# A change to a kernel

A Trainium2 kernel in Tile for eight cores. Each change is traced through the code before it is run; then its result is given, and at the end why.

## The inputs

From the reference program:

~~~python
D_MODEL = 2048
BATCH = 1
SEQ = 512
DEPTH = 2
GRID_W = 64
CTX_LEN = 256
HEAD_DIM = 128
Q_BLOCK = 128
ROPE_BASE = 10000.0
EPS = 1e-6
NEG_INF = -1e30
A_HEADS = 8
A_QK_DIM = 64
A_V_DIM = 128
B_HEADS = 8
B_KV_HEADS = 2
WINDOW = 128
NBAND = (WINDOW + Q_BLOCK - 1) // Q_BLOCK
PAD = NBAND * Q_BLOCK
BAND = (2 * NBAND + 1) * Q_BLOCK
C_HEADS = 8
C_KV_HEADS = 2
D_HEADS = 8
D_Q_RANK = 512
D_KV_RANK = 256
D_NOPE = 128
D_ROPE = 64
D_V = 128
A_Q = A_HEADS * 2 * A_QK_DIM
A_K = A_HEADS * 2 * A_QK_DIM
A_V = A_HEADS * A_V_DIM
A_IN = A_Q + A_K + A_V
B_Q = B_HEADS * HEAD_DIM
B_K = B_KV_HEADS * HEAD_DIM
B_V = B_KV_HEADS * HEAD_DIM
B_IN = B_Q + B_K + B_V
C_Q = C_HEADS * HEAD_DIM
C_K = C_KV_HEADS * HEAD_DIM
C_V = C_KV_HEADS * HEAD_DIM
C_IN = C_Q + C_K + C_V
D_IN = D_Q_RANK + D_KV_RANK + D_ROPE
MIX_WIDTH = A_HEADS * A_V_DIM + B_HEADS * HEAD_DIM
EVEN_IN = A_IN + B_IN + MIX_WIDTH
ODD_IN = C_IN + D_IN + MIX_WIDTH
N_EVEN = (DEPTH + 1) // 2
N_ODD = DEPTH // 2
def setup_float32(seed: int = 0) -> dict:
    key = jax.random.key(0)
    ks = jax.random.split(key, 23)
    n = lambda k, shape, s: jax.random.normal(k, shape, jnp.float32) * s
    gain = lambda k, shape: 1.0 + 0.02 * jax.random.normal(k, shape, jnp.float32)
    return {
        "x": n(ks[0], (BATCH, SEQ, D_MODEL), 1.0),
        "c": n(ks[1], (BATCH, D_MODEL), 1.0),
        "ctx": n(ks[2], (BATCH, CTX_LEN, D_MODEL), 1.0),
        "c_ctx": n(ks[3], (D_MODEL,), 1.0),
        "w_mod": n(ks[4], (DEPTH, D_MODEL, 3 * D_MODEL), 0.5 * D_MODEL ** -0.5),
        "b_mod": n(ks[5], (DEPTH, 3 * D_MODEL), 0.01),
        "norm_g": gain(ks[6], (DEPTH, D_MODEL)),
        "w_o": n(ks[7], (DEPTH, MIX_WIDTH, D_MODEL), MIX_WIDTH ** -0.5),
        "final_g": gain(ks[8], (D_MODEL,)),
        "e_w_in": n(ks[9], (N_EVEN, D_MODEL, EVEN_IN), D_MODEL ** -0.5),
        "a_lam_q1": n(ks[10], (N_EVEN, A_QK_DIM), 0.1),
        "a_lam_k1": n(ks[11], (N_EVEN, A_QK_DIM), 0.1),
        "a_lam_q2": n(ks[12], (N_EVEN, A_QK_DIM), 0.1),
        "a_lam_k2": n(ks[13], (N_EVEN, A_QK_DIM), 0.1),
        "a_sub_g": gain(ks[14], (N_EVEN, A_V_DIM)),
        "b_sink": n(ks[15], (N_EVEN, B_HEADS), 1.0),
        "o_w_in": n(ks[16], (N_ODD, D_MODEL, ODD_IN), D_MODEL ** -0.5),
        "c_q_g": gain(ks[17], (N_ODD, HEAD_DIM)),
        "c_k_g": gain(ks[18], (N_ODD, HEAD_DIM)),
        "d_q_a_g": gain(ks[19], (N_ODD, D_Q_RANK)),
        "d_kv_a_g": gain(ks[20], (N_ODD, D_KV_RANK)),
        "d_w_q_b": n(ks[21], (N_ODD, D_Q_RANK, D_HEADS * (D_NOPE + D_ROPE)), D_Q_RANK ** -0.5),
        "d_w_kv_b": n(ks[22], (N_ODD, D_KV_RANK, D_HEADS * (D_NOPE + D_V)), D_KV_RANK ** -0.5),
    }
def setup_float32(seed=0):
    import zlib
    import numpy as np
    out = dict(_drawn_inputs(seed))
    spreads = {}
    factors = {'b_mod': 8.0,
     'norm_g': 8.0,
     'final_g': 23.87,
     'a_lam_q1': 8.0,
     'a_lam_k1': 3.508,
     'a_lam_q2': 200.0,
     'a_lam_k2': 3.92,
     'a_sub_g': 8.0,
     'b_sink': 8.0,
     'c_q_g': 8.0,
     'c_k_g': 8.0,
     'd_q_a_g': 8.0,
     'd_kv_a_g': 8.0,
     'd_w_q_b': 5.155}
    for name, (base, spread) in spreads.items():
        noise = np.random.default_rng([zlib.crc32(name.encode()), seed]).standard_normal(out[name].shape)
        drawn = base * np.exp(spread * noise) if base else spread * noise
        out[name] = __import__('jax').numpy.asarray(drawn.astype(out[name].dtype))
    for name, factor in factors.items():
        out[name] = (out[name] * factor).astype(out[name].dtype)
    return out
def setup_inputs():
    return {k: jnp.asarray(v).astype(jnp.bfloat16) for k, v in setup_float32(0).items()}
~~~

## The kernel

This version passes the check below. Parts that the changes do not touch are left out, as marked.

~~~python
import math
import ml_dtypes
import numpy as np
import concourse.tile as tile
from concourse import bass, mybir
F32 = mybir.dt.float32
BF = mybir.dt.bfloat16
HF = mybir.dt.float16
ACT = mybir.ActivationFunctionType
ALU = mybir.AluOpType
AX = mybir.AxisListType
EPS = 1e-6
GROUPS = [list(range(8))]
MASKED = -1e30
def input_shard_spec():
    cores = ("core_a", "core_b", "hbm")
    return {
        "x": (None, None, cores),
        "ctx": (None, None, cores),
        "w_o": (None, None, cores),
        "norm_g": (None, cores),
        "final_g": (cores,),
    }
def _bc(a, d, n):
    shape = list(a.shape)
    shape[d] = n
    return a.broadcast_to(shape)
def _angles(dim):
    rows = 512 // 64
    row = np.repeat(np.arange(rows), 64).astype(np.float32)
    col = np.tile(np.arange(64), rows).astype(np.float32)
    n = dim // 4
    inv = (np.float32(10000.0) ** (-np.arange(n, dtype=np.float32) / np.float32(n))).astype(np.float32)
    ang = np.concatenate([row[:, None] * inv[None], col[:, None] * inv[None]], axis=-1)
    return np.cos(ang).astype(np.float32), np.sin(ang).astype(np.float32)
def _tables():
    c64, s64 = _angles(64)
    c128, s128 = _angles(128)
    full = np.concatenate([c64, s64, c128, s128], axis=1)
    own = np.zeros((8, 96, 192), np.float32)
    for r in range(8):
        own[r, :64] = full[64 * r:64 * r + 64]
        own[r, 64:, 0:32] = 1.0
        own[r, 64:, 64:128] = 1.0
    tT = np.zeros((128, 4, 512), np.float32)
    p = np.arange(128)
    tT[:, 0], tT[:, 1] = c64.T[p % 32], s64.T[p % 32]
    tT[:, 2], tT[:, 3] = c128.T[p % 64], s128.T[p % 64]
    perm = np.zeros((128, 2, 128), np.float32)
    for i, h in enumerate((32, 64)):
        for m in range(128):
            if (m // h) % 2 == 0:
                perm[m + h, i, m] = -1.0
            else:
                perm[m - h, i, m] = 1.0
    return tT, perm, own.reshape(8 * 96, 192)
def kernel(tc, ins, outs):
    nc = tc.nc
    out = outs[0]
    psp = nc.sync.partition_id()
    pdve = nc.vector.partition_id()
    tT, perm_np, own = _tables()
    bf = ml_dtypes.bfloat16
    full_d = nc.inline_tensor(tT.reshape(128, 2048), "rope_full")
    perm_d = nc.inline_tensor(perm_np.reshape(128, 256), "rope_perm")
    own_d = nc.inline_tensor(own, "rope_own")
    ident_d = nc.inline_tensor(np.eye(128, dtype=np.float32).astype(bf), "ident")
    q = np.arange(128)[:, None]
    k = np.arange(128)[None, :]
    masks = np.stack([np.where(k >= q, 0.0, MASKED), np.where(k <= q, 0.0, MASKED)], 1).astype(np.float32)
    mask_d = nc.inline_tensor(masks.reshape(128, 256).astype(bf), "band")
    oc = np.zeros((98, 96), np.float32)
    oc[:96] = np.eye(96)
    oc[96, :64] = 1.0
    oc[97, 64:] = 1.0
    oc_d = nc.inline_tensor(oc, "own_const")
    from contextlib import ExitStack
    with ExitStack() as es:
        cp = es.enter_context(tc.sbuf_pool(name="const", bufs=1))
        wp = es.enter_context(tc.sbuf_pool(name="weights", bufs=1))
        ap = es.enter_context(tc.sbuf_pool(name="act", bufs=1))
        tp = es.enter_context(tc.sbuf_pool(name="tmp", bufs=2))
        sp = es.enter_context(tc.sbuf_pool(name="small", bufs=3))
        ppj = es.enter_context(tc.psum_pool(name="ppj", bufs=1))
        psc = es.enter_context(tc.psum_pool(name="psc", bufs=2))
        ptp = es.enter_context(tc.psum_pool(name="ptp", bufs=1))
        po = es.enter_context(tc.psum_pool(name="po", bufs=1))
        def scores():
            return psc.tile([128, 1024], F32, name="sc")
        def pj():
            return ppj.tile([128, 1024], F32, name="pj")
        def tps(dt=HF):
            return ptp.tile([128, 1024], dt, name="tps")
        def ops():
            return po.tile([128, 512], F32, name="ops")
        def kslices(dst, src):
            nc.sync.dma_start(out=dst, in_=src.rearrange("(k p) n -> p k n", p=128))
        class Filler:
            def __init__(self, gens=()):
                self.gens = list(gens)
                self.post = []
            def add(self, *gens):
                self.gens.extend(gens)
            def later(self, n, fn):
                self.post.append([n, fn])
            def tick(self):
                for p in list(self.post):
                    p[0] -= 1
                    if p[0] <= 0:
                        self.post.remove(p)
                        p[1]()
            def run(self, n):
                for _ in range(n):
                    while self.gens:
                        try:
                            next(self.gens[0])
                            break
                        except StopIteration:
                            self.gens.pop(0)
                    self.tick()
            def drain(self):
                while self.gens or self.post:
                    self.run(1)
        cvec = cp.tile([128, 2, 16], BF, name="cvec")
        nc.scalar.dma_start(out=cvec[:, 0, :], in_=ins["c"][0].rearrange("(p k) -> p k", k=16))
        nc.scalar.dma_start(out=cvec[:, 1, :], in_=ins["c_ctx"][:].rearrange("(p k) -> p k", k=16))
        identb = cp.tile([128, 128], BF, name="identb")
        nc.scalar.dma_start(out=identb[:], in_=ident_d[:])
        vrow = ap.tile([100, 128], BF, name="kvs")
        nc.scalar.dma_start(out=vrow[0:96, :], in_=ins["b_mod"][:].rearrange("l (t p) -> (l t) p", p=128))
        nc.scalar.dma_start(out=vrow[96:100, :], in_=ins["norm_g"][:].rearrange("l (t p) -> (l t) p", p=128))
        def load_wm(name, parts):
            t = wp.tile([128, 16, len(parts), 256], BF, name=name)
            for i, (l, sec) in enumerate(parts):
                nc.sync.dma_start(
                    out=t[:, :, i, :],
                    in_=ins["w_mod"][l][:, bass.ds(psp * 256 + 2048 * sec, 256)].rearrange("(p k) n -> p k n", k=16))
            return t
        xnat = ap.tile([128, 6, 256], BF, name="xnat")
        nc.sync.dma_start(out=xnat[:, 0:4, :], in_=ins["x"][0].rearrange("(t p) n -> p t n", p=128))
        nc.sync.dma_start(out=xnat[:, 4:6, :], in_=ins["ctx"][0].rearrange("(t p) n -> p t n", p=128))
        wmA = [load_wm("t1", [(0, 0)]), load_wm("t6", [(0, 1)])]
        w0 = ins["e_w_in"][0]
        W0a = wp.tile([128, 16, 4, 128], BF, name="t4")
        def load_a(s):
            kslices(W0a[:, :, s, :], w0[:, bass.ds(psp * 128 + 1024 * s, 128)])
        load_a(2)
        load_a(0)
        ident = cp.tile([128, 128], HF, name="ident")
        nc.vector.tensor_copy(ident[:], identb[:])
        identf = cp.tile([128, 128], F32, name="identf")
        nc.vector.tensor_copy(identf[:], identb[:])
        onesb = cp.tile([128, 1], HF, name="onesb")
        nc.vector.memset(onesb[:], 1.0)
        onesf = cp.tile([128, 128], F32, name="onesf")
        nc.vector.memset(onesf[:], 1.0)
        mhalf = cp.tile([128, 8], F32, name="mhalf")
        nc.vector.memset(mhalf[:], -0.5)
        def rsqrt(dst, src):
            n = src.shape[1]
            nc.gpsimd.tensor_tensor(out=dst, in0=src, in1=mhalf[0:src.shape[0], 0:n], op=ALU.pow)
        def block(outs_, n, stream=None):
            return tc.collective(replica_groups=GROUPS, shared_outs=outs_, sems=n, stream=stream)
        def bcast(cc, i, dst, src, pat="R p f -> S p R f"):
            inc = cc.remote_dma_broadcast_einops(dst, src, remote_sem=cc.sems[i], repeat=pat)
            cc.wait_inc(cc.sems[i], inc, acquire=[dst])
        def allgather(dst, src, stream=None):
            with block([dst], 1, stream) as cc:
                bcast(cc, 0, dst, src)
        cth = cp.tile([128, 2, 16], F32, name="cth")
        nc.scalar.activation(cth[:], cvec[:], ACT.Tanh, scale=0.5)
        nc.vector.tensor_scalar(cth[:], cth[:], 0.5, 0.5, op0=ALU.mult, op1=ALU.add)
        nc.vector.tensor_tensor(out=cth[:], in0=cth[:], in1=cvec[:], op=ALU.mult)
        cs = cp.tile([128, 16, 2, 2], HF, name="cs")
        nc.vector.tensor_copy(cs[:, :, 0, :].rearrange("p k v -> p v k"), cth[:])
        nc.vector.tensor_tensor(out=cs[:, :, 1, :].rearrange("p k v -> p v k"), in0=cth[:],
                                in1=cs[:, :, 0, :].rearrange("p k v -> p v k"), op=ALU.subtract)
        vT = cp.tile([128, 100], F32, name="vT")
        bm = cp.tile([128, 6, 2], F32, name="bm")
        def load_vT():
            t_ = tps(BF)
            nc.tensor.transpose(t_[:, 0:100], vrow[:], identb[0:100, 0:100])
            nc.vector.tensor_copy(vT[:], t_[:, 0:100])
            nc.vector.tensor_copy(bm[:], vT[:, 0:96].rearrange("p (a j) -> p a j", j=16)[:, :, bass.ds(pdve * 2, 2)])
        modT = cp.tile([128, 12, 2], F32, name="modT")
        def mod_mm(ps, c0, wm, i, t):
            for k in range(16):
                nc.tensor.matmul(ps[:, c0:c0 + 4], lhsT=wm[:, k, i, 128 * t:128 * t + 128],
                                 rhs=cs[:, k].rearrange("p h v -> p (h v)"), start=(k == 0), stop=(k == 15))
        def mod_fin(ps, c0, j):
            m = sp.tile([128, 4], F32, name="mod_s")
            nc.vector.tensor_copy(m[:], ps[:, c0:c0 + 4])
            nc.vector.scalar_tensor_tensor(out=modT[:, j, :], in0=m[:, 0:2], scalar=bm[:, (j // 6) * 3 + j % 3, (j // 3) % 2:(j // 3) % 2 + 1], in1=m[:, 2:4],
                                           op0=ALU.add, op1=ALU.add)
        acol = cp.tile([128, 2, 2, 2], F32, name="acol")
        def mod_cols(l, t):
            nc.vector.tensor_scalar(acol[:, l, t, :], modT[:, l * 6 + t * 3 + 1, :], 1.0,
                                    vT[:, 96 + 2 * l + t:97 + 2 * l + t], op0=ALU.add, op1=ALU.mult)
        xT = ap.tile([128, 2, 768], F32, name="xT")
        sq = ap.tile([128, 2, 768], HF, name="sq")
        for t in range(2):
            t_ = tps(BF)
            for j in range(6):
                nc.tensor.transpose(t_[:, 128 * j:128 * j + 128], xnat[:, j, 128 * t:128 * t + 128], identb[:])
            nc.vector.tensor_copy(xT[:, t, :], t_[:, 0:768])
            nc.scalar.activation(sq[:, t, :], t_[:, 0:768], ACT.Square, scale=0.0625)
        def stats_send(cc, i, got, n):
            ps = scores()
            for d0 in range(0, n, 512):
                d1 = min(n, d0 + 512)
                for t in range(2):
                    nc.tensor.matmul(ps[0:1, d0:d1], lhsT=onesb[:], rhs=sq[:, t, d0:d1], start=(t == 0), stop=(t == 1))
            row = tp.tile([1, 768], F32, name="gth", bufs=1)
            nc.scalar.copy(row[:, 0:n], ps[0:1, 0:n])
            bcast(cc, i, got[:, 0:n], row[:, 0:n], "R v f -> S (R v) f")
        def stats_got():
            return tp.tile([8, 768], F32, name="rowg", bufs=1)
        def stats_rstd(got, n):
            ps = ops()
            for j in range(n // 128):
                nc.tensor.matmul(ps[:, j:j + 1], lhsT=got[:, 128 * j:128 * j + 128], rhs=onesf[0:8, 0:1],
                                 start=True, stop=True)
            m = sp.tile([128, 8], F32, name="rs_m")
            nc.vector.tensor_scalar(m[:, 0:n // 128], ps[:, 0:n // 128], 256.0 / 2048, EPS, op0=ALU.mult, op1=ALU.add)
            r = sp.tile([128, 8], F32, name="rs_r")
            rsqrt(r[:, 0:n // 128], m[:, 0:n // 128])
            return r
        rb = ap.tile([128, 768], F32, name="rb")
        oc = cp.tile([98, 96], F32, name="oc")
        lh2 = cp.tile([98, 96], F32, name="lh2")
        def rstd_bcast(got):
            r = stats_rstd(got, 768)
            dg = tp.tile([128, 6, 128], F32, name="u")
            nc.vector.tensor_tensor(out=dg[:], in0=_bc(identf[:].unsqueeze(1), 1, 6), in1=_bc(r[:, 0:6].unsqueeze(2), 2, 128),
                                    op=ALU.mult)
            ps = pj()
            for j in range(6):
                nc.tensor.matmul(ps[:, 128 * j:128 * j + 128], lhsT=onesf[:], rhs=dg[:, j, :], start=True, stop=True)
            nc.scalar.copy(rb[:], ps[:, 0:768])
            rbo = tp.tile([98, 96], F32, name="rbo", bufs=1)
            nc.gpsimd.memset(rbo[96:98, :], 1.0)
            nc.vector.tensor_copy(rbo[0:96, 0:64], rb[0:96, bass.ds(pdve * 64, 64)])
            nc.vector.tensor_copy(rbo[0:96, 64:96], rb[0:96, bass.ds(pdve * 32 + 512, 32)])
            nc.vector.tensor_tensor(out=lh2[:], in0=oc[:], in1=rbo[:], op=ALU.mult)
        def new_hs(name):
            return ap.tile([128, 2, 770], HF, name=name)
        def put_h(hs, l, t):
            nc.vector.tensor_scalar(hs[:, t, 0:512], xT[:, t, 0:512], acol[:, l, t, 0:1], None, op0=ALU.mult)
            nc.scalar.activation(hs[:, t, 512:768], xT[:, t, 512:768], ACT.Copy, scale=acol[:, l, t, 1:2])
            nc.gpsimd.tensor_copy(hs[:, t, 768:770], modT[:, l * 6 + t * 3, :])
        def put_lo(lo, hs, l, t):
            for v, (a, b) in enumerate([(0, 512), (512, 768)]):
                nc.vector.scalar_tensor_tensor(out=lo[:, t, a:b], in0=xT[:, t, a:b], scalar=acol[:, l, t, v:v + 1],
                                               in1=hs[:, t, a:b], op0=ALU.mult, op1=ALU.subtract)
            nc.gpsimd.tensor_tensor(out=lo[:, t, 768:770], in0=modT[:, l * 6 + t * 3, :], in1=hs[:, t, 768:770],
                                    op=ALU.subtract)
        psm = ops()
        hs = new_hs("hs")
        hl = new_hs("hown2")
        got0 = stats_got()
        hgs = [ap.tile([128, 8, 770], HF, name="big%d" % t) for t in range(2)]
        hlo = wp.tile([128, 2, 8, 770], HF, name="lo")
# ... lines 263 to 279 left out
        HI = [hgs[0][:], hgs[1][:]]
        LO = [hlo[:, 0], hlo[:, 1]]
        perm = cp.tile([128, 2, 128], F32, name="perm")
        nc.sync.dma_start(out=perm[:], in_=perm_d[:].rearrange("p (t n) -> p t n", t=2))
        townt = cp.tile([96, 192], F32, name="townt")
        nc.sync.dma_start(out=townt[:], in_=own_d[bass.ds(psp * 96, 96), :])
        nc.sync.dma_start(out=oc[:], in_=oc_d[:])
        tabT = cp.tile([128, 4, 512], F32, name="tabT")
# ... lines 288 to 292 left out
        W0g = wp.tile([128, 16, 2, 128], BF, name="t6")
        for s in range(2):
            kslices(W0g[:, :, s, :], w0[:, bass.ds(psp * 128 + 4608 + 1024 * s, 128)])
        wml.append(load_wm("t1", [later[1]]))
        load_a(3)
        W0v = wp.tile([128, 16, 256], BF, name="wo0")
        kslices(W0v[:], w0[:, 4352:4608])
        wml.append(load_wm("t1", [later[2]]))
        lamv = cp.tile([128, 4, 64], BF, name="lamv")
        for i, nm in enumerate(["a_lam_q1", "a_lam_k1", "a_lam_q2", "a_lam_k2"]):
            nc.sync.dma_start(out=lamv[:, i, :], in_=_bc(ins[nm][0:1, :], 0, 128))
        sinkb = cp.tile([128, 1], BF, name="sinkb")
        nc.sync.dma_start(out=sinkb[:], in_=_bc(ins["b_sink"][0:1, bass.ds(psp, 1)], 0, 128))
        subg = cp.tile([128, 1], BF, name="subg")
        nc.sync.dma_start(out=subg[:], in_=ins["a_sub_g"][0].rearrange("(p o) -> p o", o=1))
        mask = cp.tile([128, 256], BF, name="mask")
        nc.sync.dma_start(out=mask[:], in_=mask_d[:])
        wml.append(load_wm("t1", [later[3]]))
        W0k = wp.tile([128, 16, 256], BF, name="t1")
        kslices(W0k[:], w0[:, 4096:4352])
        rstd_bcast(got0)
        def rope(dst, src, cos, sin, g, h):
            p = src.shape[0]
            ta = tp.tile([128, 256], F32, name="ropea", bufs=1)
            tb = tp.tile([128, 256], F32, name="ropeb", bufs=1)
            va = ta[0:p, 0:g * 2 * h].rearrange("p (g t f) -> p g t f", g=g, t=2)
            vb = tb[0:p, 0:g * 2 * h].rearrange("p (g t f) -> p g t f", g=g, t=2)
            nc.vector.tensor_tensor(out=va, in0=src,
                                    in1=_bc(_bc(cos.unsqueeze(1).unsqueeze(1), 1, g), 2, 2), op=ALU.mult)
            sb = _bc(sin.unsqueeze(1), 1, g)
            nc.vector.scalar_tensor_tensor(out=vb[:, :, 0, :], in0=src[:, :, 1, :], scalar=-1.0, in1=sb,
                                           op0=ALU.mult, op1=ALU.mult)
            nc.vector.tensor_tensor(out=vb[:, :, 1, :], in0=src[:, :, 0, :], in1=sb, op=ALU.mult)
            nc.gpsimd.tensor_tensor(out=dst, in0=va, in1=vb, op=ALU.add)
        def rope_mm(src, kind, p=128):
            ps = ops()
            nc.tensor.matmul(ps[0:p, :], lhsT=perm[0:p, kind, 0:p], rhs=src, start=True, stop=True)
            return ps
        def ropeT(dst, src, ps, kind, p=128, scale=1.0):
            qc = tp.tile([128, 512], F32, name="rqc", bufs=1)
            qs = tp.tile([128, 512], F32, name="rqs", bufs=1)
            nc.vector.scalar_tensor_tensor(out=qc[0:p, :], in0=src, scalar=scale, in1=tabT[0:p, 2 * kind, :],
                                           op0=ALU.mult, op1=ALU.mult)
            nc.vector.scalar_tensor_tensor(out=qs[0:p, :], in0=ps[0:p, :], scalar=scale, in1=tabT[0:p, 2 * kind + 1, :],
                                           op0=ALU.mult, op1=ALU.mult)
            nc.gpsimd.tensor_tensor(out=dst, in0=qc[0:p, :], in1=qs[0:p, :], op=ALU.add)
        def project(s, parts, W, n):
            last = len(parts) - 1
            for i, h in enumerate(parts):
                for R in range(8):
                    a, z, k = (i == 0 and R == 0), (i == last and R == 7), 2 * R + i % 2
                    nc.tensor.matmul(s[:, 0:512], lhsT=W(k), rhs=h[:, R, 0:512], start=a, stop=z)
                    if n > 512:
                        nc.tensor.matmul(s[:, 512:n + 2], lhsT=W(k), rhs=h[:, R, 512:n + 2], start=a, stop=z)
                    else:
                        nc.tensor.matmul(s[:, 512:514], lhsT=W(k), rhs=h[:, R, 768:770], start=a, stop=z)
                    yield
        def denorm(s, n):
            bcols = sp.tile([128, 2], F32, name="bc")
            nc.vector.tensor_copy(bcols[:], s[:, n:n + 2])
            u = tp.tile([128, 768], F32, name="u")
            nc.vector.tensor_tensor(out=u[:, 0:n], in0=s[:, 0:n], in1=rb[:, 0:n], op=ALU.mult)
            nc.scalar.activation(u[:, 0:512], u[:, 0:512], ACT.Identity, bias=bcols[:, 0:1])
            if n > 512:
                nc.vector.tensor_scalar(u[:, 512:n], u[:, 512:n], bcols[:, 1:2], None, op0=ALU.add)
            return u
        fill = Filler()
        qkT = ap.tile([128, 3, 2, 768], HF, name="qkT")
        vA = ap.tile([128, 6, 128], HF, name="vA")
        gT = ap.tile([128, 2, 768], HF, name="gT")
        SB = 128 ** -0.5
        def gen_v():
            s = scores()
            yield from project(s, HI, lambda k: W0a[:, k, 2, :], 768)
            u = denorm(s, 768)
            raw = tp.tile([128, 768], HF, name="raw", bufs=1)
            nc.scalar.copy(raw[:], u[:])
            def post():
                t_ = tps()
                for j in range(6):
                    nc.tensor.transpose(t_[:, 128 * j:128 * j + 128], raw[:, 128 * j:128 * j + 128], ident[:])
                nc.scalar.copy(vA[:], t_[:, 0:768].rearrange("p (j n) -> p j n", n=128))
            fill.later(10, post)
        def gen_qk(pool, w, slot, kind, scale):
            s = pool()
            yield from project(s, HI + LO, lambda k: W0a[:, k, w, :], 768)
            u = denorm(s, 768)
            def post():
                ropeT(u[:, 0:512], u[:, 0:512], rope_mm(u[:, 0:512], kind), kind, scale=scale)
                nc.gpsimd.tensor_scalar(u[:, 512:768], u[:, 512:768], scale, None, op0=ALU.mult)
                nc.scalar.copy(qkT[:, slot, 0, :], u[:])
                nc.vector.tensor_tensor(out=qkT[:, slot, 1, :], in0=u[:], in1=qkT[:, slot, 0, :], op=ALU.subtract)
            fill.later(6, post)
        def gen_gate(W, h, hg, n):
            s = pj()
            yield from project(s, hg, lambda k: W[:, k, h, :], n)
            u = denorm(s, n)
            th = tp.tile([128, 768], HF, name="gth", bufs=1)
            nc.scalar.activation(th[:, 0:n], u[:, 0:n], ACT.Tanh, scale=0.5)
            nc.vector.scalar_tensor_tensor(out=gT[:, h, 0:n], in0=th[:, 0:n], scalar=1.0, in1=u[:, 0:n],
                                           op0=ALU.add, op1=ALU.mult)
        def own_slices(parts, name, eng):
            o = ap.tile([128, 2, 8, 98], HF, name=name)
            for t in range(2):
                nc.vector.tensor_copy(o[:, t, :, 0:64], parts[t][:, :, bass.ds(pdve * 64, 64)])
                nc.vector.tensor_copy(o[:, t, :, 64:96], parts[t][:, :, bass.ds(pdve * 32 + 512, 32)])
                nc.vector.tensor_copy(o[:, t, :, 96:98], parts[t][:, :, 768:770])
            return o
        kvg_t = []
        def gen_mod(i):
            l, sec = later[i]
            ps = ops()
            for t in range(2):
                mod_mm(ps, 4 * t, wml[i], 0, t)
                yield
            for t in range(2):
                mod_fin(ps, 4 * t, l * 6 + t * 3 + sec)
            if i == 3:
                for t in range(2):
                    mod_cols(1, t)
        def gen_own0():
            hi = own_slices(HI, "hown", 0)
            lo = own_slices(LO, "hown2", 1)
            s = pj()
            for i, h in enumerate((hi, lo)):
                for t in range(2):
                    for R in range(8):
                        nc.tensor.matmul(s[0:98, 0:256], lhsT=h[:, t, R, :], rhs=W0k[:, 2 * R + t, :],
                                         start=(i == t == R == 0), stop=(i == t == 1 and R == 7))
                        if R % 2:
                            yield
            for t in range(2):
                for R in range(8):
                    nc.tensor.matmul(s[0:98, 256:512], lhsT=hi[:, t, R, :], rhs=W0v[:, 2 * R + t, :],
                                     start=(t == R == 0), stop=(t == 1 and R == 7))
                    if R % 2:
                        yield
            ssb = tp.tile([128, 512], F32, name="rqc", bufs=1)
            nc.scalar.copy(ssb[0:98, :], s[0:98, 0:512])
            def post():
                nc.tensor.matmul(s[0:96, 512:1024], lhsT=lh2[:], rhs=ssb[0:98, :], start=True, stop=True)
                ps = s[:, 512:1024]
                kf = tp.tile([96, 256], F32, name="ckn", bufs=1)
                rope(kf[:].rearrange("p (g t f) -> p g t f", g=2, t=2),
                     ps[0:96, 0:256].rearrange("p (g t f) -> p g t f", g=2, t=2),
                     townt[:, 64:128], townt[:, 128:192], 2, 64)
                kvn = tp.tile([96, 768], HF, name="nat", bufs=1)
                nc.scalar.copy(kvn[:, 512:768], ps[0:96, 256:512])
                nc.scalar.copy(kvn[:, 0:256], kf[:])
                nc.vector.tensor_tensor(out=kvn[:, 256:512], in0=kf[:], in1=kvn[:, 0:256], op=ALU.subtract)
                def post2():
                    t_ = tps()
                    for j in range(6):
                        nc.tensor.transpose(t_[:, 96 * j:96 * j + 96], kvn[:, 128 * j:128 * j + 128], ident[0:96, 0:96])
                    kvs = ap.tile([128, 576], HF, name="kvs")
                    nc.scalar.copy(kvs[:], t_[:, 0:576])
                    kvg = ap.tile([128, 8, 576], HF, name="kvg")
                    kvg_t.append(kvg)
                    allgather(kvg[:], kvs[:], "kv")
                fill.later(10, post2)
            fill.later(3, post)
        lamp = cp.tile([128, 2, 64], F32, name="lamp")
        lams = cp.tile([128, 2], F32, name="lams")
        for i in range(2):
            nc.vector.tensor_tensor(out=lamp[:, i, :], in0=lamv[:, 2 * i, :], in1=lamv[:, 2 * i + 1, :], op=ALU.mult)
        nc.vector.reduce_sum(out=lams[:], in_=lamp[:], axis=AX.X)
        lame = cp.tile([128, 2], F32, name="lame")
        nc.scalar.activation(lame[:], lams[:], ACT.Exp)
        nlam = cp.tile([128, 1], F32, name="nlam")
        nc.vector.tensor_tensor(out=nlam[:], in0=lame[:, 1:2], in1=lame[:, 0:1], op=ALU.subtract)
        nc.vector.tensor_scalar(nlam[:], nlam[:], -0.2, None, op0=ALU.add)
        sink = cp.tile([128, 2], F32, name="sink")
        nc.vector.tensor_copy(sink[:, 0:1], sinkb[:])
        nc.vector.tensor_scalar(sink[:, 1:2], sinkb[:], -1.0, None, op0=ALU.mult)
        kap = cp.tile([128, 4], F32, name="kap")
        nc.vector.tensor_scalar(kap[:, 0:1], nlam[:], -1.0, nlam[:], op0=ALU.mult, op1=ALU.max)
        nc.vector.tensor_scalar(kap[:, 0:1], kap[:, 0:1], 1.0, None, op0=ALU.add)
        nc.vector.reciprocal(kap[:, 1:2], kap[:, 0:1])
        nc.vector.tensor_tensor(out=kap[:, 2:3], in0=kap[:, 1:2], in1=nlam[:], op=ALU.mult)
        nc.vector.tensor_scalar(kap[:, 3:4], kap[:, 1:2], kap[:, 1:2], 128 * EPS, op0=ALU.mult, op1=ALU.mult)
        sg = cp.tile([128, 1], F32, name="sg")
        nc.vector.tensor_scalar(sg[:], subg[:], 0.8 * 0.5, None, op0=ALU.mult)
        ysrc = ap.tile([128, 2, 768], HF, name="hs")
        def softmax(s_view, n, sinkcol=None, scale=1.0):
            nm = sp.tile([128, 1], F32, name="nm")
            nc.vector.tensor_reduce(out=nm[:], in_=s_view, axis=AX.X if len(s_view.shape) == 2 else AX.XY,
                                    op=ALU.max, negate=True)
            if sinkcol is not None:
                nc.vector.tensor_scalar(nm[:], nm[:], sinkcol[:, 1:2], None, op0=ALU.min)
            if not isinstance(scale, float):
                nc.vector.tensor_scalar(nm[:], nm[:], scale, None, op0=ALU.mult)
            P = tp.tile([128, 768], HF, name="P", bufs=3)
            sm = sp.tile([128, 1], F32, name="sm")
            pv = P[:, 0:n]
            if len(s_view.shape) == 3:
                pv = pv.rearrange("p (a b) -> p a b", a=s_view.shape[1])
            nc.scalar.activation(pv, s_view, ACT.Exp, bias=nm[:], scale=scale, accum_out=sm[:])
            if sinkcol is not None:
                es_ = sp.tile([128, 1], F32, name="es_")
                nc.scalar.activation(es_[:], sinkcol[:, 0:1], ACT.Exp, bias=nm[:])
                nc.vector.tensor_tensor(out=sm[:], in0=sm[:], in1=es_[:], op=ALU.add)
            return P, sm
        flip = [0]
        def evac(dst, src):
            flip[0] ^= 1
            if flip[0]:
                nc.vector.tensor_copy(dst, src)
            else:
                nc.scalar.copy(dst, src)
        def put_y(ti, h, src, scal):
            nc.vector.scalar_tensor_tensor(out=ysrc[:, h, 128 * ti:128 * ti + 128], in0=src, scalar=scal,
                                           in1=gT[:, h, 128 * ti:128 * ti + 128], op0=ALU.mult, op1=ALU.mult)
        def A_scores(ti):
            qc = slice(128 * ti, 128 * ti + 128)
            segs = [(0, 0, 512), (512, 512, 256)] if ti < 4 else [(0, 512, 256)]
            n = 768 if ti < 4 else 256
            ss = [scores(), scores()]
            for i, (a, b) in enumerate([(0, 0), (0, 1), (1, 0)]):
                for d0, k0, w in segs:
                    for m in range(2):
                        pr = slice(64 * m, 64 * m + 64)
                        nc.tensor.matmul(ss[m][:, d0:d0 + w], lhsT=qkT[pr, 0, a, qc], rhs=qkT[pr, 1, b, k0:k0 + w],
                                         start=(i == 0), stop=(i == 2))
            Ps = [softmax(ss[m][:, 0:n], n) for m in range(2)]
            (P1, s1), (P2, s2) = Ps
            r1 = sp.tile([128, 1], F32, name="r1")
            nc.vector.reciprocal(r1[:], s1[:])
            nc.vector.tensor_scalar(P1[:, 0:n], P1[:, 0:n], r1[:], kap[:, 1:2], op0=ALU.mult, op1=ALU.mult)
            r2 = sp.tile([128, 1], F32, name="r2")
            nc.vector.reciprocal(r2[:], s2[:])
            nc.vector.tensor_scalar(r2[:], r2[:], kap[:, 2:3], None, op0=ALU.mult)
            nc.vector.scalar_tensor_tensor(out=P1[:, 0:n], in0=P2[:, 0:n], scalar=r2[:], in1=P1[:, 0:n],
                                           op0=ALU.mult, op1=ALU.add)
            return P1, n
        def p_transposes(P, n, kp):
            nk = n // kp
            t_ = tps()
            for j in range(nk):
                nc.tensor.transpose(t_[0:kp, 128 * j:128 * j + 128], P[:, kp * j:kp * j + kp], ident[:])
            PT = tp.tile([128, 1024], HF, name="PT")
            evac(PT[0:kp, 0:128 * nk], t_[0:kp, 0:128 * nk])
            return PT, nk
        def A_values(ti, PT, nk):
            kt0 = 0 if ti < 4 else 4
            o = ops()
            for j in range(nk):
                nc.tensor.matmul(o[:, 0:128], lhsT=PT[:, 128 * j:128 * j + 128], rhs=vA[:, kt0 + j, :],
                                 start=(j == 0), stop=(j == nk - 1))
            junk = tp.tile([128, 128], HF, name="junk")
            ss = sp.tile([128, 1], F32, name="ss")
            nc.scalar.activation(junk[:], o[:, 0:128], ACT.Square, scale=0.0625, accum_out=ss[:])
            e = sp.tile([128, 1], F32, name="e")
            nc.vector.tensor_scalar(e[:], ss[:], 256.0 / 128, kap[:, 3:4], op0=ALU.mult, op1=ALU.add)
            rs = sp.tile([128, 1], F32, name="rs")
            rsqrt(rs[:], e[:])
            y = tp.tile([128, 128], HF, name="y")
            nc.vector.tensor_scalar(y[:], o[:, 0:128], rs[:], None, op0=ALU.mult)
            return y
        def A_out(ti, y):
            t2 = tps()
            nc.tensor.transpose(t2[:, 0:128], y[:], ident[:])
            put_y(ti, 0, t2[:, 0:128], sg[:])
        def v_out(PT, nk, kp, vparts):
            o = ops()
            for j in range(nk):
                nc.tensor.matmul(o[:, 0:128], lhsT=vparts[j], rhs=PT[0:kp, 128 * j:128 * j + 128],
                                 start=(j == 0), stop=(j == nk - 1))
            return o
        fill.add(gen_v(), gen_mod(0), gen_qk(scores, 0, 0, 0, 0.125), gen_mod(1), gen_qk(scores, 1, 1, 0, 1.0),
                 gen_mod(2), gen_gate(W0g, 0, HI, 768), gen_mod(3), gen_own0(), gen_qk(pj, 3, 2, 1, SB),
                 gen_gate(W0g, 1, HI, 768))
        fill.run(16 + 32 + 32 + 17 + 8)
        P = {0: A_scores(0)}
        for ti in range(6):
            a, b, c = (8, 6, 5) if ti < 4 else (6, 4, 3)
            fill.run(a)
            if ti < 5:
                P[ti + 1] = A_scores(ti + 1)
            PT, nk = p_transposes(*P.pop(ti), 128)
            fill.run(b)
            y = A_values(ti, PT, nk)
            fill.run(c)
            A_out(ti, y)
        fill.drain()
        ygs = [ap.tile([128, 8, 768], HF, name="big%d" % h) for h in range(2)]
# ... lines 578 to 580 left out
        wo0 = wp.tile([128, 16, 256], BF, name="wo0")
        kslices(wo0[:], ins["w_o"][0])
        w1 = ins["o_w_in"][0]
        W1b = wp.tile([128, 16, 384], BF, name="t4")
        W1x = wp.tile([128, 16, 832], BF, name="lo")
# ... lines 586 to 589 left out
        W1g = wp.tile([128, 16, 2, 128], BF, name="t6")
        for s in range(2):
            kslices(W1g[:, :, s, :], w1[:, bass.ds(psp * 128 + 2368 + 1024 * s, 128)])
        wqb = wp.tile([128, 4, 192], BF, name="wqb")
        kslices(wqb[:], ins["d_w_q_b"][0][:, bass.ds(psp * 192, 192)])
        wkvb = wp.tile([128, 2, 256], BF, name="wkvb")
        kslices(wkvb[:], ins["d_w_kv_b"][0][:, bass.ds(psp * 256, 256)])
        W1ck = wp.tile([128, 16, 256], BF, name="t1")
        kslices(W1ck[:], w1[:, 1024:1280])
        gqb = cp.tile([128, 1], BF, name="gqb")
        nc.sync.dma_start(out=gqb[:], in_=ins["c_q_g"][0].rearrange("(p o) -> p o", o=1))
        gqc = cp.tile([128, 1], F32, name="gqc")
        nc.vector.tensor_copy(gqc[:], gqb[:])
        gk = cp.tile([96, 128], BF, name="gk")
        nc.sync.dma_start(out=gk[:], in_=_bc(ins["c_k_g"][0:1, :], 0, 96))
        gqa = cp.tile([96, 512], BF, name="gqa")
        nc.sync.dma_start(out=gqa[:], in_=_bc(ins["d_q_a_g"][0:1, :], 0, 96))
        gkva = cp.tile([96, 256], BF, name="gkva")
        nc.sync.dma_start(out=gkva[:], in_=_bc(ins["d_kv_a_g"][0:1, :], 0, 96))
        fg = cp.tile([128, 256], BF, name="fg")
        nc.sync.dma_start(out=fg[:], in_=_bc(ins["final_g"][:].rearrange("(o n) -> o n", o=1), 0, 128))
        kvg0 = kvg_t[0][:]
        kTB = ap.tile([128, 768], HF, name="kTB")
        kTBl = ap.tile([128, 768], HF, name="kTBl")
        vTB = ap.tile([128, 768], HF, name="vTB")
# ... lines 615 to 620 left out
        vB = ap.tile([128, 6, 128], HF, name="vB")
# ... lines 622 to 625 left out
        def B_scores(ti):
# ... lines 627 to 629 left out
            if ti < 4:
                a, b = max(0, ti - 1), min(4, ti + 2)
                tiles = list(range(a, b)) + [4, 5]
                for j, kt in enumerate(tiles):
# ... lines 634 to 637 left out
                    if edge:
                        mk = mask[:, 0:128] if kt < ti else mask[:, 128:256]
                        nc.tensor.matmul(s[:, 128 * j:128 * j + 128], lhsT=identb[:], rhs=mk, start=False, stop=True)
            else:
                tiles = [4, 5]
# ... lines 643 to 646 left out
            r = sp.tile([128, 1], F32, name="rB")
# ... lines 648 to 650 left out
        def gen_oproj(s, wo, yg, half, t, n):
            for R in range(8):
                i = 8 * half + R
                for d0 in range(0, n, 512):
                    d1 = min(n, d0 + 512)
                    nc.tensor.matmul(s[:, d0:d1], lhsT=wo[:, i, 128 * t:128 * t + 128], rhs=yg[:, R, d0:d1],
                                     start=(i == 0), stop=(i == 15))
                yield
        P = {0: B_scores(0)}
# ... lines 660 to 678 left out
        for t in range(2):
# ... lines 680 to 684 left out
            hgs.append(ap.tile([128, 8, 770], HF, name="big%d" % t))
# ... lines 686 to 689 left out
        HI = [hgs[0][:], hgs[1][:]]
# ... lines 691 to 694 left out
        def own_mm(part, ts):
            ps, a, b, W = own_parts[part]
            for t in ts:
                for R in range(8):
                    nc.tensor.matmul(ps[0:98, a:b], lhsT=hown[:, t, R, :], rhs=W(2 * R + t),
                                     start=(t == R == 0), stop=(t == 1 and R == 7))
        for part, ts in ((0, [0]), (2, [0]), (3, [0]), (0, [1]), (1, [0, 1]), (2, [1]), (3, [1])):
            own_mm(part, ts)
        ssb = tp.tile([98, 1344], HF, name="u")
        nc.scalar.copy(ssb[:, 0:512], sB[0:98, 0:512])
        nc.vector.tensor_copy(ssb[:, 512:1344], sA[0:98, 0:832])
        rstd_bcast(got1)
        lh2h = cp.tile([98, 96], HF, name="lh2h")
        nc.vector.tensor_copy(lh2h[:], lh2[:])
        def gen_cq():
            s = pj()
            yield from project(s, HI, lambda k: W1b[:, k, 0:128], 512)
            u = denorm(s, 512)
            qsq = tp.tile([128, 512], HF, name="gth", bufs=1)
            nc.scalar.activation(qsq[:], u[:, 0:512], ACT.Square, scale=0.0625)
            nc.vector.tensor_scalar(u[:, 0:512], u[:, 0:512], gqc[:], None, op0=ALU.mult)
            def post():
                ropeT(qTC, u[:, 0:512], rope_mm(u[:, 0:512], 1), 1)
                pst = ops()
                for ti in range(4):
                    nc.tensor.matmul(pst[:, ti:ti + 1], lhsT=qsq[:, 128 * ti:128 * ti + 128], rhs=onesb[:],
                                     start=True, stop=True)
                stq = sp.tile([128, 4], F32, name="stq")
                nc.vector.tensor_scalar(stq[:], pst[:, 0:4], 256.0, 128 * EPS, op0=ALU.mult, op1=ALU.add)
                rsqrt(rq[:], stq[:])
            fill.later(8, post)
        rq = cp.tile([128, 4], F32, name="rq")
        q1T = ap.tile([128, 3, 768], HF, name="qkT")
        qTC, qTD, qpT = q1T[:, 0, 0:512], q1T[:, 1, 0:512], q1T[0:64, 2, 0:512]
        gT = ap.tile([128, 2, 768], HF, name="gT")
        fill.add(gen_cq(), gen_gate(W1g, 0, HI, 512), gen_gate(W1g, 1, HI, 512))
        fill.run(6)
        nc.tensor.matmul(sB[0:96, 0:512], lhsT=lh2h[:], rhs=ssb[:, 0:512], start=True, stop=True)
        nc.tensor.matmul(sA[0:96, 0:512], lhsT=lh2h[:], rhs=ssb[:, 512:1024], start=True, stop=True)
        nc.tensor.matmul(sA[0:96, 512:832], lhsT=lh2h[:], rhs=ssb[:, 1024:1344], start=True, stop=True)
        pq, pk, pc = sA[:, 0:512], sA[:, 512:832], sB
        st = sp.tile([96, 4], F32, name="st")
        jk = tp.tile([96, 512], HF, name="gth", bufs=1)
# ... lines 738 to 743 left out
        rst = sp.tile([96, 4], F32, name="rst")
        rsqrt(rst[:], st[:])
        nat = tp.tile([96, 1344], HF, name="nat", bufs=1)
# ... lines 747 to 750 left out
        ckn = tp.tile([96, 256], F32, name="ckn", bufs=1)
# ... lines 752 to 763 left out
        kvs1 = ap.tile([128, 384], HF, name="kvs")
        nc.scalar.copy(kvs1[:], t_[:, 0:384])
        kvg1 = ap.tile([128, 8, 384], HF, name="kvgc")
        kvg = ap.tile([128, 8, 544], HF, name="kvg")
# ... lines 768 to 777 left out
        kvs2 = ap.tile([128, 544], HF, name="kvs2")
# ... lines 779 to 784 left out
        kTC = ap.tile([128, 768], HF, name="kTB")
        vTC = ap.tile([128, 768], HF, name="vTB")
        for dst, c0 in ((kTC, 0), (vTC, 192)):
            nc.vector.tensor_copy(dst[:].rearrange("p (r n) -> p r n", n=96), kvg1[:, :, bass.ds(head * 96 + c0, 96)])
        vC = ap.tile([96, 8, 128], HF, name="vA")
# ... lines 790 to 793 left out
        SD = 192 ** -0.5
        kTD = ap.tile([128, 8, 96], HF, name="kTD")
        vD = ap.tile([96, 8, 128], HF, name="vB")
        def gen_D():
# ... lines 798 to 806 left out
            praw = tp.tile([128, 768], F32, name="u")
# ... lines 808 to 827 left out
        ysrc1 = ap.tile([128, 2, 512], HF, name="hs")
        def put_y1(ti, h, src):
            nc.vector.scalar_tensor_tensor(
                out=ysrc1[:, h, 128 * ti:128 * ti + 128], in0=src, scalar=0.5,
                in1=gT[:, h, 128 * ti:128 * ti + 128], op0=ALU.mult, op1=ALU.mult)
        def normalise(P, sm):
            r = sp.tile([128, 1], F32, name="rB")
            nc.vector.reciprocal(r[:], sm[:])
            nc.vector.tensor_scalar(P[:, 0:768], P[:, 0:768], r[:], None, op0=ALU.mult)
            return P, 768
        def C_scores(ti):
            s = scores()
            for d0, w in ((0, 512), (512, 256)):
                nc.tensor.matmul(s[:, d0:d0 + w], lhsT=qTC[:, 128 * ti:128 * ti + 128], rhs=kTC[:, d0:d0 + w],
                                 start=True, stop=True)
            return normalise(*softmax(s[:, 0:768], 768, scale=rq[:, ti:ti + 1]))
        def D_scores(ti):
            qc = slice(128 * ti, 128 * ti + 128)
            s = scores()
            for hh in range(2):
                sl = s[:, 512 * hh:512 * hh + 384]
                nc.tensor.matmul(sl, lhsT=qTD[:, qc], rhs=kTD[:, 4 * hh:4 * hh + 4, :], start=True, stop=False)
                nc.tensor.matmul(sl, lhsT=qpT[:, qc], rhs=kvg[0:64, 4 * hh:4 * hh + 4, 448:544], start=False, stop=True)
            sv = s[:].rearrange("p (a b) -> p a b", a=2)[:, :, 0:384]
            nm = sp.tile([128, 1], F32, name="nm")
            nc.vector.tensor_reduce(out=nm[:], in_=sv, axis=AX.XY, op=ALU.max, negate=True)
            nc.vector.tensor_scalar(nm[:], nm[:], SD, None, op0=ALU.mult)
            P = tp.tile([128, 768], HF, name="P", bufs=3)
            sm = sp.tile([128, 1], F32, name="sm")
# ... lines 857 to 859 left out
        wo1 = wp.tile([128, 16, 256], BF, name="wo0")
        kslices(wo1[:], ins["w_o"][1])
        yg1 = [ap.tile([128, 8, 512], HF, name="big%d" % h) for h in range(2)]
        got2 = stats_got()
        fin = wp.tile([128, 2, 8, 512], BF, name="lo")
# ... lines 865 to 868 left out
        P = {0: C_scores(0)}
# ... lines 870 to 887 left out
        x2 = ap.tile([128, 2, 512], F32, name="kvg")
# ... lines 889 to 899 left out
        ob = ap.tile([128, 4, 256], BF, name="xnat")
# ... lines 901 to 915 left out
~~~

## The check

Each version is built for the chip and then run in the instruction-level simulator with its race detector on. The run must end, and the outputs must be finite and agree with the reference within bounds. A version can fail by a data race, a semaphore race, a deadlock, NaN or inf, wrong values, a read of memory that it has not written, or a refusal by the build. The simulator fills memory that was never written with NaN and refuses most reads of bytes that still belong to an earlier tile. Tile gives a tile its slot at its first write; tiles of one tag take their slots in the order in which the code first writes them, while other ready work may be reordered; a deadlock over slots is found when the kernel is built.

## Change 1, to the kernel above

~~~diff
--- before.py
+++ after.py
@@ -85,6 +85,7 @@
         psc = es.enter_context(tc.psum_pool(name="psc", bufs=2))
         ptp = es.enter_context(tc.psum_pool(name="ptp", bufs=1))
         po = es.enter_context(tc.psum_pool(name="po", bufs=1))
+        es.enter_context(tc.manual_schedule(engines={mybir.EngineType.PE, mybir.EngineType.SP}))
         def scores():
             return psc.tile([128, 1024], F32, name="sc")
         def pj():
~~~

### Trace

1. The diff has one hunk. After the pools are opened it enters `tc.manual_schedule(engines={mybir.EngineType.PE, mybir.EngineType.SP})` on `es`, so it stays in force to the end of the kernel. It adds no buffer, bank, semaphore, shape or index. It alters who orders TensorE instructions and SP (`nc.sync`) DMAs: by its name, code order replaces the scheduler's priority order on those two queues. VectorE, ScalarE and GpSimd remain scheduled.

2. What becomes newly dangerous? A tile takes its slot at its first write, and under a tag with bufs=1 that write waits until the previous tile of the tag is released, after its last accessor. If both sit on one code-ordered queue and the first write is written before the older tile's last access, that queue waits on itself. Such inversions are harmless while other ready work may go first and the older tile's last access does not depend, directly or through other work, on the new tile's first write.

3. SP queue, tag `t1`, bufs=1. `wml.append(load_wm("t1", [later[1]]))` waits for the readers of `wml[0]`, which are the `mod_mm` matmuls of `gen_mod(0)` on PE. Does PE need something queued on SP behind that load in order to reach `gen_mod(0)`? PE first runs `rstd_bcast(got0)` and `gen_v`, using `oc` and `W0a` sections loaded by earlier SP entries. `load_a(3)`, `W0v`, `lamv`, `mask` are behind it, but `gen_v` and `gen_mod(0)` read none of them. The broadcast lines 263 to 279 are left out. No cycle shows here.

4. SP continues: `later[2]` waits for `gen_mod(1)`, `later[3]` for `gen_mod(2)`, `W0k` for `gen_mod(3)`. PE's generator order is v, mod 0, qk, mod 1, qk, mod 2, gate, mod 3, own0. Each mod needs only its own load, freed by the preceding mod, and `gen_own0` needs `W0k` after mod 3. The chain alternates SP and PE forward and closes. The later loads `wo0`, `W1b` (`t4`), `W1g` (`t6`) and `W1ck` are written after `fill.drain()`, so their predecessors' readers precede them.

5. PE with tag `ops`, bufs=1, first trips. Run 17 ends `gen_v` and starts `gen_mod(0)`, whose two matmul steps are runs 17 and 18. The qk post from run 51 carries 6, ticks at the end of that run, and fires at run 56. `gen_mod(1)` took `ops` at 51 and finished its matmuls at 52, so `rope_mm` at 56 comes after. The second qk ends at run 85 and posts at run 90, after `gen_mod(2)` at 85 and 86. No inversion.

6. PE with tag `sc`, bufs=2: `fill.run(16 + 32 + 32 + 17 + 8)` is 105 runs. 16+2+32+2+32+2+16+2 = 104, so run 105 is the first step of `gen_own0`. Both `scores()` projections are evacuated in code before `A_scores(0)`. No inversion.

7. PE with tag `pj`: `ppj` has bufs=1. `gen_own0` takes `s = pj()`, makes 16 + 8 = 24 yields, then on the next call copies `ssb`, does `fill.later(3, post)` and ends. `Filler.run` catches `StopIteration`, pops it, and in the same run calls the next generator, `gen_qk(pj, 3, 2, 1, SB)`. That executes `s = pool()` and its R=0 matmuls with `start=True`: the first write of the next `pj` tile. Then `tick` brings the counter from 3 to 2.

8. The next run writes R=1 and the counter becomes 1; the run after writes R=2 and it becomes 0. Only then does `post` run `nc.tensor.matmul(s[0:96, 512:1024], lhsT=lh2[:], rhs=ssb[0:98, :], ...)`, where `s` is still the old `pj` tile. `rope` and `nc.scalar.copy(kvn[:, 512:768], ps[0:96, 256:512])` then read it.

9. Can a second slot close this? [128, 1024] F32 is 4 KiB per partition, one slot under `bufs=1`. Can PE hardware pass the matmul ahead? The Trainium skill, on TensorE, says only LDWEIGHTS is pulled ahead and MATMULs stay in program order. So in code order, PE's R=0 matmul waits for the old tile's release, which needs the post matmul queued three R-steps behind it on PE. In the version above, the scheduler could place the post matmul first; the new line removes that freedom.

10. Remaining inversions: the partly omitted layer-1 code is not judged; `gen_cq`'s printed post uses `ops`, not its `pj` tile. Finding: the `pj` wait is a certain cycle of PE with itself, met in the first attention loop, and slot deadlocks surface when the kernel is built. The SP change alone showed no cycle. The forecast is a deadlock; the remaining doubt is how strictly the mode holds code order.

Verdict before the run: it deadlocks (chance of passing: 5 in 100).

### Result

The version deadlocked.

~~~text
concourse.bass_interp.DeadlockException: Deadlock detected!
Tile big0_1349 (needed by I-1351, InstRemoteDMABroadcastHostgenTriggerAnt from kernel.py::580) is waiting for a slot of tag 'big0' (without tag= or offset=, a tile's tag is its name) of pool 'act' (bufs=1); all of that tag's slots are held by big0_193.
Tile big1_1350 (needed by I-1351, InstRemoteDMABroadcastHostgenTriggerAnt from kernel.py::580) is waiting for a slot of tag 'big1' (without tag= or offset=, a tile's tag is its name) of pool 'act' (bufs=1); all of that tag's slots are held by big1_194.
Tile pj_963 (needed by I-964, InstMatmult from kernel.py::345) is waiting for a slot of tag 'pj' (without tag= or offset=, a tile's tag is its name) of pool 'ppj' (bufs=1); all of that tag's slots are held by pj_822.
Tile t4_1357 (needed by I-1359, InstDMACopy from kernel.py::98) is waiting for a slot of tag 't4' (without tag= or offset=, a tile's tag is its name) of pool 'weights' (bufs=1); all of that tag's slots are held by t4_142.
If the tiles on a line above must be live at the same time, raise bufs= for their tag or give some of them another tag.
Core 0, ins I-965, InstMatmult from kernel.py::347 deadlocked waiting for instruction I-964, InstMatmult from kernel.py::345 to start in instruction I-965
Core 0, ins I-966, InstMatmult from kernel.py::345 deadlocked waiting for instruction I-965, InstMatmult from kernel.py::347 to start in instruction I-966
Core 0, ins I-966, InstMatmult from kernel.py::345 deadlocked waiting for instruction I-964, InstMatmult from kernel.py::345 to start in instruction I-966
Core 0, ins I-967, InstMatmult from kernel.py::347 deadlocked waiting for instruction I-966, InstMatmult from kernel.py::345 to start in instruction I-967
Core 0, ins I-967, InstMatmult from kernel.py::347 deadlocked waiting for instruction I-965, InstMatmult from kernel.py::347 to start in instruction I-967
[cut]
~~~

## Trying a fix

Steps 7 to 9 found this fault: pj_963, first written by I-964 at line 345, waits on pj_822, the tile of `gen_own0` that the delayed `post` still needs. Giving that matmul its own `ops()` tile frees `pj` at the `ssb` copy; the printed message is cut.

~~~diff
--- before.py
+++ after.py
@@ -432,6 +432,6 @@
             nc.scalar.copy(ssb[0:98, :], s[0:98, 0:512])
             def post():
-                nc.tensor.matmul(s[0:96, 512:1024], lhsT=lh2[:], rhs=ssb[0:98, :], start=True, stop=True)
-                ps = s[:, 512:1024]
+                ps = ops()
+                nc.tensor.matmul(ps[0:96, :], lhsT=lh2[:], rhs=ssb[0:98, :], start=True, stop=True)
                 kf = tp.tile([96, 256], F32, name="ckn", bufs=1)
                 rope(kf[:].rearrange("p (g t f) -> p g t f", g=2, t=2),
~~~

The 512 columns fill one `ops` tile exactly, and no PSUM is added. `gen_mod(3)` has finished with `ops` by then, and `A_values` and `rope_mm` write theirs without a fill step between, so TensorE never waits on its own later work there. The old `pj` tile ends at a ScalarE copy. The main risk is a second inversion in the left-out layer-1 lines, such as `gen_D`, which this stop could have hidden. Chance of passing: 70 in 100.

The patched version passed the check.

The run confirms that the patch clears the deadlock and that the layer-1 lines, the left-out ones included, hide no second fault that the check reports; it was not run on a chip. The patch cures the fault and keeps code order on both engines. In exchange, `post`'s matmul and its readers now share the single `ops` slot with `A_values` and `rope_mm`.

## Why change 1 failed

Under code order on TensorE, where TensorE makes the first write of a one-slot tag's next tile, the old tile must have its last TensorE use, and any TensorE work that its other readers need, written before that first write. Otherwise the new write waits for a release that depends on a matmul queued behind it on the same engine. This follows from the slot rule stated under the check and from the message.

The passing kernel has the same lines; there the scheduler could issue `post`'s matmul before the next projection. With the patch, the old tile's last access is `nc.scalar.copy(ssb[0:98, :], s[0:98, 0:512])`, written before that projection.

On a chip. The build stops while the instructions are being ordered, so no program exists and nothing reaches a chip.

The trace in hindsight. The forecast was right. Steps 7 to 9 decided it: the 24 yields, `gen_qk` opening in the run that ends `gen_own0`, and `post` firing after R = 0, 1 and 2 recount correctly, and the patched version, which moves only that matmul and the reads of its result, passes. Step 6 is false in "Both `scores()` projections": three are filled before `A_scores(0)`, namely `gen_v` and two `gen_qk(scores, ...)`; its conclusion is unaffected. Step 3's claim that the load waits for "the readers of `wml[0]`" rests on left-out lines, where that tile's tag stands. The first result settles step 10's doubt: the mode holds code order strictly enough to deadlock.

To carry over. When an engine that was scheduled freely is put in code order, check every late use of a tile, delayed callbacks above all: that engine must not meet the first write that needs the tile's slot before its own last instruction that the old tile's release depends on.
